# A change to a kernel

A Trainium2 kernel in Tile. Each change is traced through the code before it is run; then its result is given, and at the end why.

## The inputs

From the reference program:

~~~python
D_MODEL = 1024
BATCH = 1
SEQ = 512
DEPTH = 1
GLA_HEADS = 4
GLA_DK = 128
GLA_DV = 256
GLA_GATE_RANK = 16
GLA_GATE_NORM = 16.0
GLA_CHUNK = 64
SWA_HEADS = 16
SWA_KV_HEADS = 4
SWA_HEAD_DIM = 64
SWA_WINDOW = 128
SWA_BLOCK = 128
ROPE_THETA = 500000.0
ROPE_DIM = SWA_HEAD_DIM // 4
PEER_HEADS = 8
PEER_NKEYS = 128
PEER_EXPERTS = PEER_NKEYS * PEER_NKEYS
PEER_QDIM = 256
PEER_TOPK = 16
PEER_TOKEN_BLOCK = 128
NORM_EPS = 1e-6
GLA_KW = GLA_HEADS * GLA_DK
GLA_VW = GLA_HEADS * GLA_DV
SWA_QW = SWA_HEADS * SWA_HEAD_DIM
SWA_KVW = SWA_KV_HEADS * SWA_HEAD_DIM
IN_SPLITS = (GLA_KW, GLA_KW, GLA_VW, GLA_VW, GLA_GATE_RANK, SWA_QW, SWA_KVW, SWA_KVW, D_MODEL, D_MODEL)
IN_WIDTH = sum(IN_SPLITS)
IN_SPLIT_POINTS = tuple(int(v) for v in np.cumsum(IN_SPLITS)[:-1])
kernel_name = 'hybrid_gla_swa_sink_peer'
_drawn_inputs = setup_inputs
def setup_inputs(seed: int = 0) -> dict:
    key = jax.random.key(seed)
    ks = jax.random.split(key, 17)
    f32 = jnp.float32
    nrm = lambda k, shape, scale: jax.random.normal(k, shape, f32) * scale
    return {
        'x': nrm(ks[0], (BATCH, SEQ, D_MODEL), 1.0),
        'norm_mix_g': 1.0 + nrm(ks[1], (DEPTH, D_MODEL), 0.02),
        'w_in': nrm(ks[2], (DEPTH, D_MODEL, IN_WIDTH), D_MODEL ** -0.5),
        'w_gk2': nrm(ks[3], (DEPTH, GLA_GATE_RANK, GLA_KW), GLA_GATE_RANK ** -0.5),
        'b_gk': nrm(ks[4], (DEPTH, GLA_KW), 0.1),
        'gla_norm_g': 1.0 + nrm(ks[5], (DEPTH, GLA_DV), 0.02),
        'q_norm_g': 1.0 + nrm(ks[6], (DEPTH, SWA_HEAD_DIM), 0.02),
        'k_norm_g': 1.0 + nrm(ks[7], (DEPTH, SWA_HEAD_DIM), 0.02),
        'attn_sinks': nrm(ks[8], (DEPTH, SWA_HEADS), 0.1),
        'w_branch_a': nrm(ks[9], (DEPTH, GLA_VW, D_MODEL), GLA_VW ** -0.5),
        'w_branch_b': nrm(ks[10], (DEPTH, SWA_QW, D_MODEL), SWA_QW ** -0.5),
        'w_out': nrm(ks[11], (DEPTH, D_MODEL, D_MODEL), D_MODEL ** -0.5),
        'norm_ffn_g': 1.0 + nrm(ks[12], (DEPTH, D_MODEL), 0.02),
        'w_peer_q': nrm(ks[13], (DEPTH, D_MODEL, PEER_HEADS * PEER_QDIM), D_MODEL ** -0.5),
        'peer_sub_keys': nrm(ks[14], (DEPTH, PEER_HEADS, 2, PEER_NKEYS, PEER_QDIM // 2), (PEER_QDIM // 2) ** -0.5),
        'peer_u': nrm(ks[15], (DEPTH, PEER_EXPERTS, D_MODEL), D_MODEL ** -0.5),
        'peer_v': nrm(ks[16], (DEPTH, PEER_EXPERTS, D_MODEL), D_MODEL ** -0.5),
    }
def setup_inputs(seed=0):
    import zlib
    import numpy as np
    out = dict(_drawn_inputs(seed))
    spreads = {}
    factors = {'norm_mix_g': 3.965,
     'b_gk': 4.169,
     'gla_norm_g': 8.0,
     'q_norm_g': 8.0,
     'k_norm_g': 8.0,
     'attn_sinks': 8.0,
     'norm_ffn_g': 8.0,
     'w_peer_q': 3.943,
     'peer_sub_keys': 3.952,
     'peer_u': 4.374,
     'peer_v': 3.92}
    for name, (base, spread) in spreads.items():
        noise = np.random.default_rng([zlib.crc32(name.encode()), seed]).standard_normal(out[name].shape)
        drawn = base * np.exp(spread * noise) if base else spread * noise
        out[name] = __import__('jax').numpy.asarray(drawn.astype(out[name].dtype))
    for name, factor in factors.items():
        out[name] = (out[name] * factor).astype(out[name].dtype)
    return out
~~~

## The kernel

This version passes the check below. Parts that the changes do not touch are left out, as marked.

~~~python
from contextlib import ExitStack
import numpy as np
import concourse.bass as bass
import concourse.tile as tile
from concourse import mybir
from concourse._compat import with_exitstack
F32 = mybir.dt.float32
F32R = mybir.dt.float32r
BF = mybir.dt.bfloat16
I32 = mybir.dt.int32
U32 = mybir.dt.uint32
AF = mybir.ActivationFunctionType
OP = mybir.AluOpType
AX = mybir.AxisListType
PSUM = bass.MemoryType.PSUM
DRAM = bass.MemoryType.DRAM
D = 1024
T = 512
NT = 4
KB = 8
EPS = 1e-6
NEG = -1e30
SM = dict(gmix=(0, 8), gffn=(8, 16), glag=(16, 18), bgk=(18, 22), qg=(22, 86), kg=(86, 150),
          sink=(150, 166), cos=(166, 198), sin=(198, 230))
NSM = 230
WB = (2, 3)
NGA = 5
NXU = 3
RS = (4, 7, 8, 10, 11, 11, 12, 12, 13, 13, 14, 14, 15, 15, 16, 16, 17, 17, 18, 18, 19, 19, 20, 20, 21, 21, 22, 22)
POOLLO = 8
DS = (1, 3, 5, 7, 9, 11, 13, 16)
LO = ((0, 2, 16, 0), (2, 2, 8, 32), (4, 4, 4, 48), (8, 8, 1, 64))
GH = [[f"gk{h}", f"gq{h}", f"gv{h}", f"gv{h}"] for h in range(4)]
UNITS = (["skv"] * 4 + ["glr"] + ["sq"] * 8 + ["gr"] * 8 + ["gb"] * 8
         + GH[0] + GH[1] + ["wb"] * WB[0] + GH[2] + ["wb"] * (WB[1] - WB[0]) + GH[3] + ["wb"] * (8 - WB[1])
         + ["ga"] * NGA + ["wa", "ga"] * (8 - NGA) + ["wa"] * NGA + ["wo"] * 8 + ["wpq"] * 16)
NB = 128
N0 = 92
NRP = 11
NOO = 4
AHEAD = 3
LEAD = 23
TAIL = 3
SLACK = 3.0
DUTY = 0.97
# ... lines 46 to 52 stand in the diff
XP_ = XG * XR
TG = 128 + XG
TB = 128 - XG
TD = T - TG
CT, CL = 32, 32
NGR = (TD - 128) // 4
NCT = (TD - 128 - CL) // CT
GA, GB = NCT * 4 * CT, (1 + 128 // CL) * 4 * CL
GO = GA + 4 * CL
assert NCT * CT + CL == TD - 128
CQ = CT // 4
PIECES = [(0, GA, 0, NCT * CT, CT), (GA, GA + GB, NCT * CT, TD, CL)] if CL < CT else [(0, GA + GB, 0, TD, CT)]
PHASES = [(0, N0), (N0, N0 + 20), (N0 + 20, NB)]
DENSE = [(kind, b) for lo, hi in PHASES for kind in "UV" for b in range(lo, hi)]
@with_exitstack
def tile_block(ctx, tc, xT, wst, smalls, wgk2, keysT, uT, vv, uv_rows, out):
    nc = tc.nc
    ctx.enter_context(tc.manual_schedule())
    P = ctx.enter_context(tc.tile_pool(name="keep", bufs=1, side="left"))
    PS = ctx.enter_context(tc.tile_pool(name="psum", bufs=1, space=PSUM))
    sF = ctx.enter_context(ExitStack())
    F = sF.enter_context(tc.tile_pool(name="front", bufs=1, side="right"))
    xt = F.tile([128, KB, T], F32, name="xt", tag="gr")
    sm = P.tile([128, NSM], F32, name="sm")
    nc.sync.dma_start(sm, smalls)
    def S(n):
        return sm[:, SM[n][0]:SM[n][1]]
    ones = F.tile([128, 128], F32, name="ones")
    nc.vector.memset(ones, 1.0)
    eps = P.tile([128, 1], F32, name="eps")
    nc.vector.memset(eps, EPS)
    jp = F.tile([128, 128], I32, name="jp")
    nc.gpsimd.iota(jp, pattern=[[1, 128]], base=0, channel_multiplier=-1)
    ident = P.tile([128, 128], F32, name="ident")
    nc.vector.tensor_scalar(ident, jp, 0.0, None, op0=OP.is_equal)
    DR = ctx.enter_context(tc.tile_pool(name="scratch", bufs=1, space=DRAM))
    g3 = DR.tile([NB // 4 * 128 * 512, 1], F32, name="g3")
    zero = F.tile([128, 128], F32, name="zero")
    nc.gpsimd.memset(zero, 0.0)
    zq = [0]
    def zero_fill():
        if zq[0] < 16:
            nc.sync.dma_start(g3.rearrange("(n p a b) c -> n p a (b c)", n=16, p=128, b=128)[zq[0]],
                              zero[:, None, :].to_broadcast([128, 8, 128]))
            zq[0] += 1
    class Stream:
        def __init__(self, nraw, nsp, ahead):
            self.src, self.raw, self.hi, self.sp = [], {}, {}, {}
            self.nraw, self.nsp, self.ahead = nraw, nsp, ahead
            self.nd = self.nh = self.ns = 0
            self.lo_eng = lambda u: nc.gpsimd
            self.defer, self.goal, self.more = False, 0, 0
        def tile(self, tag, dt, u, n):
            k = u - len(UNITS)
            if k >= 0 and k % (n + 1) == n:
                return Dn.tile([128, 1024], dt, name=f"{tag}{u}", tag=tag + "x", bufs=1)
            return P.tile([128, 1024], dt, name=f"{tag}{u}", tag=tag, bufs=n)
# ... lines 110 to 141 left out
    for i in range(len(UNITS)):
        st.src.append(wst[i])
    if uT is not None:
        for kind, b in DENSE:
            st.src.append(uT[b] if kind == "U" else vv[b])
# ... lines 147 to 163 left out
    def proj(w, act, n=T, c0=0, bank=None, each=None):
        whi, wlo = w
        ahi, alo = act
        ps = bank if bank is not None else mbank()
        whi = whi.rearrange("p (k c) -> p k c", k=KB)
        wlo = wlo.rearrange("p (k c) -> p k c", k=KB)
        for kb in range(KB):
# ... lines 171 to 173 left out
            if each is not None:
                each()
        return ps
    def tproj(w, act, banks, kb0, kk, N, first, last, each=None):
# ... lines 178 to 180 left out
        for k in range(kk):
            kb = kb0 + k
            for t in range(NT):
                if each is not None:
# ... lines 185 to 201 left out
    W = sW.enter_context(tc.tile_pool(name="swa", bufs=1, side="left"))
# ... lines 203 to 265 left out
    def heads_norm(raw, nt, t, g):
# ... lines 267 to 269 left out
        r4 = raw.rearrange("p t (h d) -> p t h d", d=64)
# ... lines 271 to 280 left out
        rotate(r4, [x[:, t:t + nt] for x in (cos, sin, cos, sin)], nt, nh)
    def rotate(r4, tabs, nt, nh):
        x1, x2 = r4[:, :, :, 0:8], r4[:, :, :, 8:16]
# ... lines 284 to 293 left out
    def q_prep(c):
# ... lines 295 to 298 left out
        r4 = raw.rearrange("p t (h d) -> p t h d", d=64)
# ... lines 300 to 313 left out
        for t in range(0, NT, 2):
            nc.vector.tensor_tensor(r4[:, t:t + 2], r4[:, t:t + 2], rr[:, 8 * t:8 * t + 16].rearrange(
                "p (t h) -> p t h", h=8)[:, :, :, None].to_broadcast([128, 2, 8, 64]), OP.mult)
        yield 4
        rotate(r4, [qrot[:, i] for i in range(4)], NT, 8)
# ... lines 319 to 344 left out
    def swa():
        st_ = {}
        def a(i):
# ... lines 348 to 375 left out
            for j in range(4):
                nc.scalar.activation(p[:, j], m[:, j], AF.Exp, bias=nm[:, j:j + 1], accum_out=den[:, j:j + 1])
# ... lines 378 to 425 left out
    side = []
    def step(n=1):
        for _ in range(n):
            while side:
                try:
                    next(side[0])
                    break
                except StopIteration:
                    side.pop(0)
    def flush():
        while side:
            step()
    wait = [0]
    def tick():
        wait[0] -= 1
        while wait[0] <= 0 and side:
            try:
                wait[0] += next(side[0]) or 4
            except StopIteration:
                side.pop(0)
        wait[0] = max(wait[0], 0)
    side.append(x_norm())
    def evac(dst, src, t, dve=None):
        if t % 2 if dve is None else dve:
# ... lines 450 to 452 left out
    banks = [mbank() for _ in range(NT)]
# ... lines 454 to 459 left out
    side.append(k_prep())
# ... lines 461 to 483 left out
    side.append(decay())
    for c in range(2):
        banks = [mbank() for _ in range(NT)]
# ... lines 487 to 491 left out
        side.append(q_prep(c))
# ... lines 493 to 495 left out
    def gr_act(d):
        fill.append(lambda: nc.scalar.activation(gb[:, d], gr[:, d], AF.Tanh, scale=0.5))
        late.append(d)
# ... lines 499 to 504 left out
    for d in range(8):
        w = unit("gr")
        if d == NR:
            flush()
            gb = F.tile([128, KB, T], F32, name="gb", tag="gb")
            side.append(swa())
# ... lines 511 to 519 left out
    for d in range(8):
# ... lines 521 to 526 left out
        (fill.append if st.defer else lambda f: f())(lambda d=d: nc.scalar.activation(gb[:, d], gb[:, d], AF.Tanh, scale=0.5))
# ... lines 528 to 533 left out
    G = sG.enter_context(tc.tile_pool(name="gla", bufs=1, side="right"))
    oT = F.tile([128, 8, T], F32, name="oT", tag="A16")
    am = []
    for i in range(2):
        a_ = G.tile([128, NT, 128], F32, name=f"am{i}")
        nc.gpsimd.memset(a_, 0.0)
        am.append(a_)
    qk, vh = {}, {}
    def rr_step(n=1):
        for _ in range(n):
            if side:
                g = side.pop(0)
                try:
                    next(g)
                    side.append(g)
# ... lines 549 to 557 left out
    def gla_units(h):
# ... lines 559 to 565 left out
        banks = [mbank()[:, :256] for _ in range(NT)]
# ... lines 567 to 576 left out
    def gla(h):
# ... lines 578 to 631 left out
        for t in range(3):
# ... lines 633 to 637 left out
            stt.append(n)
# ... lines 639 to 650 left out
        for eb in range(2):
            s_ = G.tile([128, T], F32, name="gsq", tag="gt", bufs=3)
            nc.scalar.activation(s_, oT[:, 2 * h + eb], AF.Square)
            sqs.append(s_)
# ... lines 655 to 673 left out
    for _ in gla_units(0):
        pass
    side.append(gla(0))
    for _ in gla_units(1):
        rr_step(1)
    for _ in wb_units(range(0, WB[0])):
        rr_step(1)
    side.append(gla(1))
    for _ in gla_units(2):
        rr_step(1)
    for _ in wb_units(range(WB[0], WB[1])):
        rr_step(1)
    side.append(gla(2))
    for _ in gla_units(3):
        rr_step(1)
    side.append(gla(3))
    for _ in wb_units(range(WB[1], 8)):
# ... lines 691 to 718 left out
    M = sM.enter_context(tc.tile_pool(name="merge", bufs=1, side="right"))
# ... lines 720 to 743 left out
    XP = ctx.enter_context(tc.tile_pool(name="xtok", bufs=1, side="left"))
# ... lines 745 to 751 left out
    RA = sR.enter_context(tc.tile_pool(name="work", bufs=1, side="left"))
# ... lines 753 to 815 left out
    vt, it, w1, w2 = slot(name="vals"), slot(U32, "idx"), slot(name="w1"), slot(name="w2")
# ... lines 817 to 848 left out
        top16([(best[:, t, h], posu[:, t, h], cdt[h % 2][:, t], c2t[t]) for t in range(NT)])
    for hp in range(17):
        if hp < 16:
            w = unit("wpq")
            ps = proj(w, XU if hp < NXU else XN)
            if hp == 0:
                xn_hi(0)
            if hp < NXU:
                nc.vector.tensor_tensor(qpt[hp], ps, rb, OP.mult)
            else:
                nc.scalar.copy(qpt[hp % 2], ps)
            qps[hp] = qpt[hp if hp < NXU else hp % 2]
            if hp == 0:
                for kb in range(1, KB):
                    xn_hi(kb)
                    xn_lo(kb - 1)
                xn_lo(KB - 1)
        if hp:
            scores(hp - 1)
        if hp % 2 and hp >= 3:
            cands((hp - 3) // 2)
        if hp == NXU - 1:
            for hf in range(4):
                xtok_fill((xtok, xtk2)[hf // 2], hf // 2 * 128, (128, XP_)[hf // 2], hf % 2)
            nc.sync.dma_start(x2d, xtk2[0:XP_, :])
            sF.close()
            Dn = ctx.enter_context(tc.tile_pool(name="dense", bufs=1, side="right"))
            R = sR.enter_context(tc.tile_pool(name="route", bufs=1, side="left"))
            gate = R.tile([128, NT, 8, 16], F32, name="gate")
            best = gate
            idf = R.tile([128, NT, 2, 16, 8], BF, name="idf")
            idd = R.tile([128, NT, 16, 8], BF, name="idd")
            iof = R.tile([128, 128], F32, name="iof")
            nc.gpsimd.iota(iof, pattern=[[1, 128]], base=0, channel_multiplier=0, allow_small_or_imprecise_dtypes=True)
            qb = Dn.tile([128, 4096], F32, name="qb", tag="gbuf", bufs=2)
            qpt = [qb[:, i * T:(i + 1) * T] for i in range(2)]
            kys = qb[:, 2 * T:2 * T + 2048].rearrange("p (a b) -> p a b", b=128)
            nc.sync.dma_start(kys[:, NXU - 1:], keysT[:, NXU - 1:])
            ky.update({i: kys[:, i] for i in range(NXU - 1, 16)})
        if hp == 9:
            c16 = R.tile([128, 16, 8], BF, name="c16")
            clo = R.tile([128, 16, 8], BF, name="clo")
            for c_, steps in ((c16, ((0, 16, 1, 0),)), (clo, LO)):
                for a0, na, st_, b0 in steps:
                    nc.gpsimd.iota(c_[:, a0:a0 + na], pattern=[[st_, na], [0, 8]], base=b0, channel_multiplier=0,
                                   allow_small_or_imprecise_dtypes=True)
    cands(7)
    gd = DR.tile([NB // 4, 128, GO], F32, name="gd")
    hs = DR.tile([N0 // 2 - NRP, 128, 2 * TD], F32, name="hs")
    eidx, eid2 = [misc[:, a:b].bitcast(I32) for a, b in ((0, 128), (384, 384 + XS))]
    wgt, hd, wgt2, hd2 = [misc[:, a:b] for a, b in ((128, 256), (256, 384), (384 + XS, 384 + 2 * XS),
                                                    (384 + 2 * XS, 384 + 3 * XS))]
    def tree(dst, m):
        for n in (1, 2, 4):
            nc.vector.tensor_tensor(m[:, 0::2 * n], m[:, 0::2 * n], m[:, n::2 * n], OP.add)
            if n < 4:
# ... lines 905 to 910 stand in the diff
    def positions():
        pf = posu.rearrange("p t h k -> p (t h k)")
        sl = [slot(dt, "pt_") for dt in (F32, F32, U32)]
        i3, i1, q, q2, m = sl[0][:, 0:512], sl[0][:, 512:], sl[1][:, 0:512], sl[1][:, 512:], sl[2][:, 0:512]
        nc.vector.tensor_scalar(i3, pf, 64.0, 0.75, OP.is_ge, OP.mult)
        nc.vector.tensor_scalar(i1, pf, 32.0, None, OP.is_ge)
        nc.vector.scalar_tensor_tensor(q, pf, 48.0, i3, OP.is_ge, OP.add)
        yield
        nc.vector.scalar_tensor_tensor(q2, q, 0.5, i1, OP.mult, OP.add)
        nc.vector.tensor_scalar(m, q2, -8.0, 15.0, OP.mult, OP.add)
        nc.vector.tensor_tensor(m, m, pf, OP.bitwise_and)
        nc.vector.tensor_copy(kh(pbf[:, 1]), m.rearrange("p (t h k) -> p t k h", t=NT, h=8))
    def eq_mult(t, sd):
        eq = R.tile([128, 16, 128], BF, name="eq", tag="eq", bufs=1)
        e4 = eq.rearrange("p a (k h) -> p a k h", h=8)
        pk = pb[:, sd, t].rearrange("p (k h) -> p k h", h=8)
        nc.vector.tensor_tensor(e4, pk[:, None].to_broadcast([128, 16, 16, 8]),
                                (c16 if sd else clo)[:, :, None, :].to_broadcast([128, 16, 16, 8]),
                                OP.is_equal if sd else OP.is_ge)
        ix = idf[:, t, 1] if sd else idd[:, t]
        nc.vector.tensor_tensor(e4, e4, ix[:, :, None, :].to_broadcast([128, 16, 16, 8]), OP.mult)
        return eq
    def decode(t):
        ij = R.tile([128, 2, 128], F32, name="ij", tag="ij", bufs=2)
        for sd in range(2):
            eq = eq_mult(t, sd)
            yield
            yield from tree(ij[:, sd], eq)
        gf = gate[:, t].rearrange("p h k -> p k h")
        if t == 0:
            nc.vector.scalar_tensor_tensor(eidx, ij[:, 0], 128.0, ij[:, 1], OP.mult, OP.add)
# ... lines 942 to 948 stand in the diff
        gk = eg[:, 1]
        nc.vector.tensor_copy(gk.rearrange("p (k h) -> p k h", h=8), gf)
        if t == 1:
            nc.vector.scalar_tensor_tensor(eg[:, 0].bitcast(I32), ij[:, 0], 128.0, ij[:, 1], OP.mult, OP.add)
            def copy(r):
                n = min(XS, 128 - r * XS)
                nc.sync.dma_start(misc[r * XG:(r + 1) * XG, 384:384 + 2 * XS].rearrange("p (s k) -> p s k", s=2)[:, :, 0:n],
                                  eg[0:XG, :, r * XS:r * XS + n])
            gout.extend([lambda r=r: copy(r) for r in range(XR)])
        yield
        p = PS.tile([128, 3, 128], F32, name="ijp", tag="PT")
        for i, s_ in enumerate((ij[:, 0], ij[:, 1], gk)):
            nc.tensor.transpose(p[:, i], s_, ident)
        ijg = R.tile([128, 3, 128], F32, name="ijg", tag="ijg", bufs=2)
        nc.scalar.copy(ijg, p)
# ... lines 964 to 972 stand in the diff
        tf = R.tile([128, 4], F32, name="tf")
        nc.vector.tensor_copy(tf[:, 0:2], tk[:, 0:2])
        nc.vector.scalar_tensor_tensor(tf[:, 2:3], tf[:, 1:2], 3.0, tf[:, 0:1], OP.mult, OP.add)
        nc.vector.tensor_copy(r4, ij[:, 0])
        nc.vector.tensor_scalar(r4, r4, 3, None, OP.bitwise_and)
# ... lines 978 to 1003 stand in the diff
    def xfer(us):
        dma[0] += us / DUTY
    def onehot(n):
        t, t0 = divmod(TG + 4 * n, 128)
        ijg = ijgs[t]
        o = slot(F32, "oh").rearrange("p (s k x) -> p s k x", s=2, k=4)
        nc.vector.tensor_tensor(o[:, 0], iof[:, None, :].to_broadcast([128, 4, 128]),
                                ijg[:, 1, t0:t0 + 4][:, :, None].to_broadcast([128, 4, 128]), OP.is_equal)
        for k in range(4):
            nc.vector.tensor_scalar(o[:, 1, k], iof, ijg[:, 0, t0 + k:t0 + k + 1], ijg[:, 2, t0 + k:t0 + k + 1],
                                    OP.is_equal, OP.mult)
        hot[n] = o
    def gmm(n):
        c, q = divmod(n, CQ)
        if gout:
            gout.pop(0)()
        if q == 0:
            gbs[c] = Dn.tile([128, 128, CT if c < NCT else CL], F32, name="gbuild", tag="gbuf", bufs=2)
        o = hot.pop(n)
        p = PS.tile([128, 4, 128], F32, name="gp", tag=("M2", "M3", "O")[n % 3])
        for k in range(4):
            nc.tensor.matmul(p[:, k], o[:, 0, k], o[:, 1, k], start=True, stop=True)
        nc.scalar.copy(gbs[c].rearrange("p i t -> p t i")[:, q * 4:q * 4 + 4, :], p)
        if q == CQ - 1 or n == NGR - 1:
            g = gbs.pop(c).rearrange("p (q i) t -> p q (i t)", i=4)
            o0, o1 = c * 4 * CT, min((c + 1) * 4 * CT, GO)
            def put(x):
                nc.sync.dma_start(gd[x:x + 4, :, o0:o1].rearrange("q j x -> j q x"), g[:, x:x + 4])
                xfer(0.9)
            gout.extend([lambda x=x: put(x) for x in range(0, 32, 4)])
    def route():
        b32 = gate.rearrange("p t h k -> p (t h) k")
        for i in range(2):
            for sd in range(2):
                nc.scalar.copy(idf[:, :, sd, :, 4 * i:4 * i + 4], idx[i][:, :, sd::2, :].rearrange("p t h a -> p t a h"))
        nc.scalar.copy(idd[:, :, 0], idf[:, :, 0, 0])
        nc.vector.tensor_tensor(idd[:, :, 1:16], idf[:, :, 0, 1:16], idf[:, :, 0, 0:15], OP.subtract)
        yield
        mx = R.tile([128, 32], F32, name="gmax")
        nc.vector.tensor_copy(mx, b32[:, :, 0])
        nc.vector.tensor_tensor(b32, b32, mx[:, :, None].to_broadcast([128, 32, 16]), OP.subtract)
        nc.scalar.activation(b32, b32, AF.Exp)
        nc.vector.tensor_copy(kh(pbf[:, 0]), posu.rearrange("p t h k -> p t k h"))
        pos_ = positions()
        next(pos_)
        dve[0] += 4.5
        yield
# ... lines 1051 to 1068 stand in the diff
            next(d1)
            dve[0] += c
            yield
# ... lines 1072 to 1085 stand in the diff
            yield
        dec = None
        for i in range(NGR):
            t = (TG + 4 * i) // 128 + 1
            k = i - (128 * (t - 1) - TG) // 4 if t > 2 else i
            if t < NT - 1 and k in DS:
                if k == DS[0]:
                    dec = decode(t)
                next(dec, None)
                dve[0] += 1.15
            if i + AHEAD < NGR:
                onehot(i + AHEAD)
                dve[0] += 1.62
            gmm(i)
            pe[0] += 0.896
            yield
    late, early, used, acc2 = [False], [0], [-1], []
    nxt, born = [], {}
    sel = XP.tile([128, XG], F32, name="sel")
    nc.gpsimd.tensor_tensor(sel, ident[:, 0:XG], ident[:, XG:2 * XG], OP.add)
    for r in range(2, XR):
        nc.gpsimd.tensor_tensor(sel, sel, ident[:, r * XG:(r + 1) * XG], OP.add)
    nc.gpsimd.memset(misc[:, 384:384 + 2 * XS], 0.0)
    pend = []
    def gates():
        for h, w in pend:
            nc.scalar.activation(h, h, AF.Gelu)
            nc.scalar.activation(h, h, AF.Copy, scale=w)
        pend.clear()
    def gather():
        slots = [("v", s_) for s_ in range(128)] + [("y", s_) for s_ in range(XS)]
        n_ = len(slots)
        use = {"v": (128, hd, wgt, eidx), "y": (XP_, hd2, wgt2, eid2)}
        xs_ = {"v": xtok}
        acc = {"v": XP.tile([128, D], F32, name="accv", tag="xtk2")}
        nc.sync.dma_start(acc["v"], x1s[:, 0])
        rows, grp, n = {}, None, 0
        def issue(k):
            nonlocal grp, n
            while n < min(n_, k + (3 if late[0] else 2)):
                for i in range(min(2 if late[0] else 1, n_ - n)):
                    if late[0]:
                        if i == 0:
                            grp = Dn.tile([128, 2, 2 * D], F32, name="rows", tag="gbuf", bufs=2)
                        rows[n] = grp[:, i]
                    else:
                        rows[n] = R.tile([128, 2 * D], F32, name="row", tag="er", bufs=2)
                        early[0] = n + 1
                    ix = use[slots[n][0]][3]
                    nc.gpsimd.indirect_dma_start(
                        out=rows[n], out_offset=None, in_=uv_rows,
                        in_offset=bass.IndirectOffsetOnAxis(ap=ix[:, slots[n][1]:slots[n][1] + 1], axis=0))
                    n += 1
                    pool[0] += 1.5
                    born[n - 1] = max(pe[0], pool[0])
                    xfer(2.54)
# ... lines 1142 to 1144 left out
        for k in range(n_ + 1):
            if k:
                gates()
                kind, s_ = slots[k - 1]
                m, h_, w_, _ = use[kind]
# ... lines 1150 to 1164 left out
            if k == 112:
                xs_["y"] = Lt.tile([128, D], F32, name="xtk3")
                nc.sync.dma_start(xs_["y"][0:XP_, :], x2d)
            if k < n_:
                kind, s_ = slots[k]
                m, h_, w_, _ = use[kind]
                cur, hc = rows[k][0:m, 0:D], h_[0:m, s_:s_ + 1]
                nc.vector.scalar_tensor_tensor(cur, cur, 1.0, xs_[kind][0:m, :], OP.mult, OP.mult, accum_out=hc)
                pend.append((hc, w_[0:m, s_:s_ + 1]))
                if late[0]:
                    gates()
                dve[0] += 1.22
                used[0] = k
                nxt.clear()
                yield
        acc2.append(acc["y"])
    ring, gts, wrs, ws, accs = {}, {}, {}, {}, {}
    later, two = [], [None]
    def get(kind, b):
        assert DENSE[pos[0] - base] == (kind, b)
        pos[0] += 1
        xfer(1.27)
        return st.get(pos[0] - 1)
    def h_step(b, each=None):
        w = get("U", b)
        if b < N0 and b % 4 < 2:
            if b % 2 == 0:
                two[0] = PS.tile([128, 2, 512], F32, name="hp2", tag="S2")
            bank = two[0][:, b % 2]
        else:
            bank = PS.tile([128, 512], F32, name="hp", tag=f"M{b % 2}")
        ps = proj(w, XN, n=TD, c0=TG, bank=bank, each=each)
        p = b // 2
        spill = NRP <= p < N0 // 2
        if b % 2 == 0:
            if spill:
                ring[p] = Dn.tile([128, 2, TD], F32, name="hw", tag="hw", bufs=2)
            else:
                ring[p] = Dn.tile([128, 2, TD], F32, name="ring", tag="ring", bufs=NRP)
        gates()
        nc.scalar.activation(ring[p][:, b % 2], ps[:, :TD], AF.Gelu)
        pe[0] += 24 * (TD / 2400 + 0.014)
        if spill and b % 2:
            nc.scalar.dma_start(hs[p - NRP], ring.pop(p).rearrange("p i t -> p (i t)"))
            xfer(0.9)
        for f in later[:2]:
            f()
        del later[:2]
    def h_load(p):
        if NRP <= p < N0 // 2:
            ring[p] = Dn.tile([128, 2, TD], F32, name="ring", tag="ring", bufs=NRP)
            nc.sync.dma_start(ring[p].rearrange("p i t -> p (i t)"), hs[p - NRP])
            xfer(0.9)
    def g_load(q, eng=nc.sync):
        g = Lt.tile([128, GA + GB], F32, name="gt", tag="gt", bufs=2)
        eng.dma_start(g[:, 0:GO], gd[q])
# ... lines 1221 to 1227 stand in the diff
        c0 = p % 2 * 2
        g, h = gts[p // 2], ring.pop(p)
        wr = Lt.tile([128, 2, TD], F32, name="wr", tag="wr", bufs=2)
        for x0, x1, t0, t1, ct in PIECES:
            nc.vector.tensor_tensor(wr[:, :, t0:t1].rearrange("p i (c t) -> p i c t", t=ct),
                                    h[:, :, t0:t1].rearrange("p i (c t) -> p i c t", t=ct),
                                    g[:, x0:x1].rearrange("p (c i t) -> p i c t", i=4, t=ct)[:, c0:c0 + 2], OP.mult)
        dve[0] += (4 * TD + 150 + 150 * len(PIECES)) / 960
        hi = Lt.tile([128, 2, TD], F32R, name="wh", tag="wh", bufs=3)
        nc.scalar.copy(hi, wr)
        wrs[p] = (wr, hi)
    def w_b(p):
        wr, hi = wrs.pop(p)
        lo = Lt.tile([128, 2, TD], F32R, name="wl", tag="wl", bufs=2)
        nc.vector.tensor_tensor(lo, wr, hi.bitcast(F32), OP.subtract)
        for i in range(2):
            ws[2 * p + i] = (hi[:, i], lo[:, i])
    def v_mm(c, b, w, first, last):
        vh_, vl_ = w
        hi, lo = ws[b]
        cs = slice(c * 128, (c + 1) * 128)
        for i, (v_, a) in enumerate(((vh_, hi), (vh_, lo), (vl_, hi))):
            nc.tensor.matmul(accs[c][:, 0:TD], v_[:, cs], a, start=(first and i == 0), stop=(last and i == 2))
    def v_step(b, first, last):
        w = get("V", b)
        for c in range(8) if first else range(7, -1, -1):
            v_mm(c, b, w, first, last)
        ws.pop(b)
        pe[0] += 24 * (TD / 2400 + 0.014)
    base = len(UNITS)
    def lo_eng(u):
        if u - base < POOLLO:
            return nc.gpsimd
        dve[0] += 1.142
        return nc.vector
    st.lo_eng, st.more = lo_eng, 1
    r_ = route()
    per = [NGR / (N0 - LEAD - TAIL - 6) / KB]
    due = [0.0]
    def feed():
        due[0] += per[0]
        while due[0] >= 1:
            due[0] -= 1
            if next(r_, 0) == 0:
                per[0] = 0.5
                if gout:
                    gout.pop(0)()
    def pump():
        for x in (dve, dma, pool):
            x[0] = max(x[0], pe[0] - SLACK)
        for _ in range(2):
            if side and max(dve[0], dma[0], pool[0] - (0 if late[0] else POOLQ)) < pe[0] + SLACK:
                if nxt and not late[0] and pe[0] < born[nxt[0]] + LAND:
                    break
                u = used[0]
                step()
                if used[0] > u:
                    break
    def sum_phase(ph):
        def add(c, src):
            nc.vector.tensor_tensor(yT[:, c], yT[:, c], src, OP.add)
            dve[0] += 0.47
        if ph:
            ev = Lt.tile([128, 2, TD], F32, name="ev", tag="wr", bufs=2)
        for c in (7, 6):
            if ph:
                nc.scalar.copy(ev[:, 7 - c], accs[c][:, 0:TD])
                later.append(lambda c=c: add(c, ev[:, 7 - c]))
            else:
                nc.scalar.copy(yT[:, c], accs[c][:, 0:TD])
        for c in range(5, -1, -1):
            a = accs[c][:, 0:TD]
            later.append(lambda c=c, a=a: add(c, a) if ph else nc.scalar.copy(yT[:, c], a))
    def finish(c):
        z = yT[:, c]
        nc.vector.tensor_tensor(z, z, accs[c][:, 0:TD], OP.add)
        def tr():
            p = PS.tile([128, 4, 128], F32, name="yt", tag=BANKS[c])
            cs = slice(c * 128, (c + 1) * 128)
            for t in range(1, NT):
                n = TB if t == 1 else 128
                a = 128 * t - TG + 128 - n
                nc.tensor.transpose(p[0:n, t], z[:, a:a + n], ident)
            nc.vector.tensor_tensor(xr[0:TB, 1, cs], xr[0:TB, 1, cs], p[0:TB, 1], OP.add)
            nc.vector.tensor_tensor(xr[:, 2:4, cs], xr[:, 2:4, cs], p[:, 2:4], OP.add)
            if c % 4 == 0:
                ch = slice(c * 128, (c + 4) * 128)
                for t in range(1, NT):
                    n = TB if t == 1 else 128
# ... lines 1317 to 1323 stand in the diff
                w_a(b0 // 2)
                w_b(b0 // 2)
                w_a(b0 // 2 + 1)
            h_step(b, feed if LEAD <= b < N0 - GL else None)
            if b == RS[0]:
# ... lines 1329 to 1336 stand in the diff
                while early[0]:
                    step()
                sR.close()
                Lt = ctx.enter_context(tc.tile_pool(name="late", bufs=1, side="right"))
                yT = Lt.tile([128, 8, TD], F32, name="yT")
            if b == N0 - GL:
                assert next(r_, 0) == 0
                while gout:
                    gout.pop(0)()
# ... lines 1346 to 1358 stand in the diff
        big = PS.tile([128, 2, 512], F32, name="oacc", tag="S2")
        for c, tg in enumerate(BANKS):
            accs[c] = big[:, c] if c < 2 else PS.tile([128, 512], F32, name="oa", tag=tg)
        end = b1 == NB
        for b in range(b0, b1 - 2 if end else b1):
            p = b // 2
            if not ph and b % 2 == 0 and p:
                h_load(p - 1 + NRP)
            if b % 4 == 1 and b // 4 + 2 < NB // 4:
                g_load(b // 4 + 2)
            if b % 2 and p + 2 < b1 // 2:
                w_a(p + 2)
            pump()
            if b % 2 == 0 and p + 1 < b1 // 2:
                w_b(p + 1)
            v_step(b, b == b0, b == b1 - 1)
            pump()
            if b == NB - 6:
                flush()
                xr = Dn.tile([128, 4, D], F32, name="xr", tag="gbuf", bufs=2)
                nc.sync.dma_start(xr[0:TB, 1], x1s[XG:, 1])
                nc.sync.dma_start(xr[0:XG, 0], x1s[0:XG, 1])
                nc.sync.dma_start(xr[:, 2:4], x1s[:, 2:4])
        if not end:
            sum_phase(ph)
    wl_ = [get("V", NB - 2), get("V", NB - 1)]
    trs = []
    for c in range(7, -1, -1):
        for i in range(2):
            v_mm(c, NB - 2 + i, wl_[i], False, i == 1)
        trs.append(finish(c))
        if len(trs) > 2:
            trs.pop(0)()
        if c == 3:
            for hf in range(2):
                ch = slice(hf * 512, (hf + 1) * 512)
                ps = PS.tile([128, 512], F32, name="xo", tag=f"M{1 - hf}")
                nc.tensor.matmul(ps[0:XG, :], sel[0:XP_, :], acc2[0][0:XP_, ch], start=True, stop=True)
                nc.vector.tensor_tensor(xr[0:XG, 0, ch], xr[0:XG, 0, ch], ps[0:XG, :], OP.add)
            nc.sync.dma_start(out[128:TG, :], xr[0:XG, 0])
    for f in trs:
        f()
def layout(inputs):
    f = np.float32
    A = {k: np.asarray(v) for k, v in inputs.items()}
    x = A["x"][0]
    win = A["w_in"][0]
    o = np.cumsum([0, 512, 512, 1024, 1024, 16, 1024, 256, 256, 1024, 1024])
    gq, gk, gv, gr, _, sq, sk, sv, ga, gb = [win[:, o[j]:o[j + 1]] for j in range(10)]
    heads = []
    for b in range(8):
        h = 8 * (b // 4) + b % 4
        heads += [h, h + 4]
    cols = np.concatenate([np.arange(h * 64, h * 64 + 64) for h in heads])
    sq = sq[:, cols]
    def ws(w):
# ... lines 1415 to 1428 left out
    for u in UNITS:
        wst.append(parts[u][n.get(u, 0)])
# ... lines 1431 to 1452 left out
def kernel(**inputs):
# ... lines 1454 to 1457 left out
    for name, a in layout(inputs).items():
        arrays[f"in_{name}_dram"] = a
        args.append(nc.dram_tensor(f"in_{name}_dram", a.shape, mybir.dt.from_np(a.dtype), kind="ExternalInput").ap())
    args.append(nc.dram_tensor("out_0_dram", (T, D), F32, kind="ExternalOutput").ap())
# ... lines 1462 to 1465 left out
~~~

## The check

Each version is built for the chip and then run in the instruction-level simulator with its race detector on. The run must end, and the outputs must be finite and agree with the reference within bounds. A version can fail by a data race, a semaphore race, a deadlock, NaN or inf, wrong values, a read of memory that it has not written, or a refusal by the build. The simulator fills memory that was never written with NaN and refuses most reads of bytes that still belong to an earlier tile. Tile gives a tile its slot at its first write; tiles of one tag take their slots in the order in which the code first writes them, while other ready work may be reordered; a deadlock over slots is found when the kernel is built. The race detector takes semaphore waits and drains, with what follows from them, as order. Queue order serves between TensorE's matmuls and transposes, except in the row-tile case below; on another engine it does not order a compute instruction's write after an earlier compute instruction's read, whatever the distance. It also counts as data races, when nothing orders them, two engines on one PSUM bank and 32-partition quadrant, reads included; two matmuls from different row tiles of one tiling mode into one bank and quadrant; and two Pool instructions in which different Q7 cores both read or both write the same 16 partitions, the cores being counted from each operand's start partition. A wait on an engine's compute instruction covers its earlier compute instructions. Most reads of SBUF or PSUM bytes last written under another tensor's name are refused, padding included.

## Change 1, to the kernel above

~~~diff
--- before.py
+++ after.py
@@ -46,7 +46,6 @@
 LAND = 10.0
 POOLQ = 6.0
 GL = 4
-HD = (3, 2, 2, 3, 2, 2, 2, 0, 0)
 XG = 32
 XR = 128 // XG
 XS = -(-128 // XR)
@@ -905,6 +904,7 @@
                 yield
         nc.vector.tensor_tensor(dst, m[:, 0], m[:, 8], OP.add)
     pb = R.tile([128, 2, NT, 128], BF, name="pb")
+    w3g = R.tile([128, 128], F32, name="w3g")
     pbf = pb.rearrange("p s t x -> p s (t x)")
     def kh(v):
         return v.rearrange("p (t k h) -> p t k h", t=NT, h=8)
@@ -942,7 +942,7 @@
             nc.vector.tensor_copy(wgt.rearrange("p (k h) -> p k h", h=8), gf)
             return
         if t == 3:
-            nc.vector.tensor_copy(w3.rearrange("p (k h) -> p k h", h=8), gf)
+            nc.vector.tensor_copy(w3g.rearrange("p (k h) -> p k h", h=8), gf)
             place(ij)
             return
         eg = R.tile([128, 2, 128], F32, name="eg", tag="eg")
@@ -964,9 +964,10 @@
         ijgs[t] = ijg
     addr = XP.tile([128, 128], I32, name="addr")
     w3 = XP.tile([128, 128], F32, name="w3")
-    scs, heads = [], [[] for _ in range(8)]
+    keys, scs, sums, done = [], [], [], []
     def place(ij):
-        r4 = R.tile([128, 128], I32, name="r4")
+        f = R.tile([128, 128], F32, name="pf")
+        r4 = f.bitcast(I32)
         tk = R.tile([128, 4], I32, name="tk")
         nc.gpsimd.iota(tk[:, 0:1], pattern=[[0, 1]], base=0, channel_multiplier=1)
         nc.vector.tensor_scalar(tk[:, 1:2], tk[:, 0:1], 128 - CL, None, OP.bitwise_and)
@@ -978,26 +979,28 @@
         a = ij[:, 1]
         nc.vector.scalar_tensor_tensor(a, ij[:, 0], 32.0, a, OP.mult, OP.add)
         nc.vector.tensor_scalar(a, a, 512.0, tf[:, 2:3], OP.mult, OP.add)
-        f = R.tile([128, 128], F32, name="pf")
         nc.vector.tensor_copy(f, r4)
-        nc.vector.scalar_tensor_tensor(addr, f, CL - 16384.0, a, OP.mult, OP.add)
-    def scatter(h, k):
-        c = k * 8 + h
+        nc.vector.scalar_tensor_tensor(a, f, CL - 16384.0, a, OP.mult, OP.add)
+        nc.vector.tensor_copy(addr, a)
+        keys.extend((a, f))
+    def total(c):
+        k, same = keys
+        nc.vector.scalar_tensor_tensor(same, k, k[:, c:c + 1], w3g, OP.is_equal, OP.mult, accum_out=w3[:, c:c + 1])
+        dve[0] += 0.4
+    def scatter(c):
         nc.gpsimd.nop()
         i = nc.gpsimd.indirect_dma_start(
             out=g3, out_offset=bass.IndirectOffsetOnAxis(ap=addr[:, c:c + 1], axis=0), in_=w3[:, c:c + 1],
-            in_offset=None, compute_op=OP.add).ins
-        tc.declare_no_dep(i, group=f"head{h}", reason="a token's experts differ within a head")
-        tc.add_to_no_dep_group(f"head{h}", i)
-        heads[h].append(i)
-        if h and k == 0:
-            after(i, h - 1)
-        pool[0] += 2.3
-        xfer(0.33)
-    def after(i, h):
-        for o in heads[h]:
+            in_offset=None).ins
+        tc.declare_no_dep(i, group="places", reason="a place is only ever written with one value")
+        tc.add_to_no_dep_group("places", i)
+        done.append(i)
+        pool[0] += 1.6
+        xfer(0.25)
+    def after(i):
+        for o in done:
             tc.add_manual_dep(i, o.name, mybir.DependencyInfo(mybir.DependencyClass.Sync, mybir.DependencyReason.DATA),
-                              reason="the same place can be another head's")
+                              reason="reads what they write")
     ijgs, hot, gbs = {}, {}, {}
     pe, dve, dma, pool = [0.0], [0.0], [0.0], [0.0]
     gout = []
@@ -1051,18 +1054,18 @@
         next(pos_, None)
         dve[0] += 3.5
         yield
-        d3 = decode(3)
+        d0 = decode(0)
         for c in (2.4, 0.9, 0.5, 2.7, 0.9, 0.5):
-            next(d3)
+            next(d0)
             dve[0] += c
             yield
         ss = R.tile([128, 32], F32, name="gsum")
         nc.vector.tensor_reduce(ss, b32, AX.X, OP.add)
         nc.vector.reciprocal(ss, ss)
         nc.vector.tensor_tensor(b32, b32, ss[:, :, None].to_broadcast([128, 32, 16]), OP.mult)
-        next(d3, None)
-        dve[0] += 4.5
-        scs.extend((h, k) for h in range(8) for k in range(16))
+        next(d0, None)
+        dve[0] += 2.0
+        side.append(gather())
         yield
         d1 = decode(1)
         for c in (2.4, 0.9, 0.5, 2.7, 0.9, 0.5):
@@ -1072,14 +1075,15 @@
         next(d1)
         dve[0] += 0.8
         yield
-        d0 = decode(0)
+        d3 = decode(3)
         for c in (2.4, 0.9, 0.5, 2.7, 0.9, 0.5):
-            next(d0)
+            next(d3)
             dve[0] += c
             yield
-        next(d0, None)
-        dve[0] += 0.5
+        next(d3, None)
+        dve[0] += 2.5
         next(d1, None)
+        sums.extend(range(128))
         for i in range(AHEAD):
             onehot(i)
             dve[0] += 1.62
@@ -1221,7 +1225,7 @@
         i = eng.dma_start(g[:, GO:], g3.rearrange("(q p x) c -> q p (x c)", p=128, x=512)[q]).ins
         if q == 0:
             assert not scs
-            after(i, 7)
+            after(i)
         xfer(1.8)
         gts[q] = g
     def w_a(p):
@@ -1317,7 +1321,6 @@
                     nc.sync.dma_start(out[(t + 1) * 128 - n:(t + 1) * 128, ch], xr[0:n, t, ch])
         return tr
     BANKS = ("S2", "S2", "PT", "O", "M2", "M3", "M0", "M1")
-    b_s = NB
     for ph, (b0, b1) in enumerate(PHASES):
         for b in range(b0, b1):
             if b == b1 - 1:
@@ -1329,8 +1332,6 @@
                 dve[0] = 27.0
             for _ in range(RS.count(b)):
                 next(r_)
-            if b == RS[-1]:
-                side.append(gather())
             if b == N0 - TAIL - 4:
                 late[0] = True
             if b == N0 - TAIL - 1:
@@ -1346,13 +1347,16 @@
                 g_load(0, nc.gpsimd)
                 g_load(1, nc.gpsimd)
             pool[0] = max(pool[0], pe[0] - SLACK)
-            if scs:
-                b_s = min(b_s, b)
-                k = HD[(b - b_s) % len(HD)]
-                for x in scs[:k]:
-                    scatter(*x)
-                del scs[:k]
-            if b >= RS[-1]:
+            for c in scs:
+                scatter(c)
+            scs.clear()
+            if sums:
+                n = round(len(sums) / max(N0 - GL - 2 - b, 1) + (b % 2 - 0.5) / 2)
+                for c in sums[:n]:
+                    total(c)
+                scs.extend(sums[:n])
+                del sums[:n]
+            if b >= RS[0]:
                 pump()
         while later:
             later.pop(0)()
~~~

### Trace

1. The diff, in order.
 - `HD` is removed.
 - `w3g` [128,128] F32 is added in R.
 - `decode(3)` writes `w3g` instead of `w3`.
 - `place` makes `r4` a bitcast of `pf`, computes the place in `a`, copies it to `addr` and stores `keys`.
 - `total(c)` is new and writes column c of `w3`.
 - `scatter(c)` drops `compute_op=OP.add`. All scatters share one no-dep group, "places", and the per-head `after` is gone.
 - `route` decodes token tiles 0, 1, 3 instead of 3, 1, 0. `gather()` is appended inside it.
 - `g_load(0)` waits for all of `done`.
 - The block loop drives `sums` and `scs`, and `pump` runs from `RS[0]`.

2. Space in R: `w3g` adds 512 bytes per partition, and the separate `r4` of 512 bytes goes. The net change is zero.

3. `place`: does `r4` alias `f` safely? `tensor_copy(r4, ij[:, 0])` writes the bytes, the bitwise AND is in place, and `tensor_copy(f, r4)` reads int32 and writes fp32 at identical addresses. Source and destination coincide exactly rather than partly overlap, and all operands belong to one tensor. Expert (i,j) gives (32i+j)·512 + token part − (i%4)·16352. That equals (i//4)·65536 + j·512 + (i%4)·32 + token part, all exact integers below 2^24. The float key therefore identifies a place exactly.

4. `total(c)`: `k` and the pointer scalar `k[:, c:c+1]` are F32 in SBUF, `w3g` is F32, and the dump goes to `same`, the dead `f`. `accum_out=w3[:, c:c+1]` sums the selected weights, the form `gather` already uses. Two equal keys select the same set in the same order, so their columns hold equal totals. The values are right without accumulation.

5. Does `keys[0]`, a view of an `ij` tile with `bufs=2`, survive? The `ij` tiles are first written as d0, d1, d3, then decode(2). The third follows d0's last read. The fourth takes d1's slot after its transposes. No fifth exists: in the NGR loop `t < NT - 1` admits only t=2. The key tile stays until R closes.

6. `route` yields: 3 before d0, 6 in d0 (total 9), one after normalising (10), 6 in d1 (16), one after `next(d1)` (17), 6 in d3 (23), then three one-hots (26). `RS` has 28 entries. The tenth resume is at b=13, where d0 finishes `eidx` and normalised `wgt` before `side.append(gather())`. The twenty-fourth is at b=20, where d3 finishes and `sums.extend(range(128))` runs after `w3g` and `keys` exist. `next(d1, None)` precedes `onehot(0)`, which reads `ijgs[1]`.

7. Do sums and scatters finish before `assert not scs`? At b=20, 128/66−0.25 rounds to 2 totals. Around the middle the rate stays near two. At b=85 the divisor is 1 and +0.25 rounds to the whole remainder. Its scatters are issued at b=86. At b=88 both lists are empty, when R closes and `g_load(0)` runs.

8. Can the earlier gather reach `if k == 112`, which needs `Lt`, before b=88? A block costs 3.856 of PE time, one row 2.54/0.97=2.62 of modelled DMA time, and weights take 1.31 per block. From b=13 to 88 are 75 blocks. Even 2.5 of DMA room per block gives about 72 rows plus slack, below 112. `Lt` exists in time. The index copies for the "y" slots come from `gout`, drained by b=88, and k=112 precedes slot 128.

9. Does starting `gather` early build a wait cycle? A gather on Pool waits for a row released by an earlier DVE instruction. The `tk` iota follows in program order and DVE waits for it afterwards. Every edge points backwards. `accv` reuses `xtk2`, last read by the `x2d` DMA at hp=2. Lines 1142-1144 and 1150-1164 are left out.

10. Reads of g3: `g_load(0)` on Pool waits for every scatter in `done`. `g_load(1)` is issued behind it on the same sequencer, after those waits. `g_load(2)` reuses a `gt` slot released by readers of q=0. The reads are ordered after the writes.

11. Writes of g3 against each other: is every overlapping pair ordered? Old code waited at the first scatter of head h on all sixteen of head h−1. Only same-head scatters ran together, and their places differ. New code puts all 128 into "places" and adds no edge between them. The columns are c = k·8+h, so neighbours are eight different heads.

12. Can two heads of one token choose the same expert? Nothing in `setup_inputs` makes the heads' choices disjoint. With independent choices, 28 head pairs × 16·16 / 16384 is about 0.44 coincidences per token, some 56 over 128 tokens. Such a pair writes the same four bytes of g3 from two DMAs. About 12 % have columns less than eight apart, so even a limited window in flight would probably contain a few.

13. Does something else order them? Each scatter waits for its `w3` column from DVE, which says nothing about a neighbouring scatter landing. Pool issue order is not completion order: the Trainium skill's DMA page says two DMAs through one engine are not ordered, nothing orders DMAs across the 16 engines, and the completion semaphore is the available ordering. The `nop` is no completion wait. Gather waits concern other DMAs and do not cover the scatters issued just before.

14. Equal values make the bytes in g3 right either way, but the detector's stated criterion is unordered access to the same memory. The old kernel passing with concurrent same-head scatters fits a detector that looks at actual addresses. It could also fit one that honours the declared group, which would let this version through; the printed lines do not decide that.

15. Weighing: build, space, numeric values, tile lifetimes and the final read of g3 close. What remains is the set of unordered duplicate writes to g3 across heads, formerly closed by `after(i, h - 1)`. They appear with these random inputs before any output comparison. The forecast is a reported data race in DRAM, tempered by the possibility that the no-dep declaration is honoured.

Verdict before the run: it fails with a data race (chance of passing: 45 in 100).

### Result

The version failed with a data race.

~~~text
RaceCondition: Single-core race (core 0)
WRITE(g3_79) without proper synchronization with prior op WRITE(g3_79) that updates DMASW6_49 to 16, but this WRITE only waited on DMASW6_49 >= 0. Both are SDMA packets (numbered per (queue, engine) ring, over the whole run, in the order their producers registered them): prior is packet #6 on SWDGE queue 0 (qPoolDynamic) engine 10; current is packet #8 on SWDGE queue 0 (qPoolDynamic) engine 10: same ring (engine 10), but no packet from #6 up to (not including) #8 carries DMB or WB, and a bit on the later packet itself orders nothing before it. Remedy: DMB or WB on the earlier packet (or one be [cut]
Prior Instruction I-6422 :  PL DMACopy wait:S[DVE_49]>=1059 out=[dt.float32@g3_79_set:[[1, 2097152], [1, 1]]] in=[dt.float32@w3_5484_set+2:[[128, 128], [1, 1]], dt.int32@addr_5483_set+2:[[128, 128], [1, 1]], R[Pool_last_index_6420]] queue=qPoolDynamic mode=Copy oob_is_err=True cce_op=AluOpType.bypass single_packet=False ant_dge_precooked=False  update:S[DMASW6_49]+=16
Current Instruction I-6465 :  PL DMACopy wait:S[DVE_49]>=1074 out=[dt.float32@g3_79_set:[[1, 2097152], [1, 1]]] in=[dt.float32@w3_5484_set+4:[[128, 128], [1, 1]], dt.int32@addr_5483_set+4:[[128, 128], [1, 1]], R[Pool_last_index_6463]] queue=qPoolDynamic mode=Copy oob_is_err=True cce_op=AluOpType.bypass single_packet=False ant_dge_precooked=False  update:S[DMASW0_49]+=16
~~~

## Trying a fix

Step 11 found this. Prior I-6422 (w3 +2, packet #6) is head 2's column, current I-6465 (+4, packet #8) head 4's; the current waits only for DMASW6_49 >= 0. Head-major issue with a completion wait at each head's first column restores the missing order.

~~~diff
--- before.py
+++ after.py
@@ -993,6 +993,8 @@
             out=g3, out_offset=bass.IndirectOffsetOnAxis(ap=addr[:, c:c + 1], axis=0), in_=w3[:, c:c + 1],
             in_offset=None).ins
-        tc.declare_no_dep(i, group="places", reason="a place is only ever written with one value")
-        tc.add_to_no_dep_group("places", i)
+        tc.declare_no_dep(i, group=f"head{c % 8}", reason="a token's experts differ within a head")
+        tc.add_to_no_dep_group(f"head{c % 8}", i)
+        if c < 8:
+            after(i)
         done.append(i)
         pool[0] += 1.6
@@ -1001,5 +1003,5 @@
         for o in done:
             tc.add_manual_dep(i, o.name, mybir.DependencyInfo(mybir.DependencyClass.Sync, mybir.DependencyReason.DATA),
-                              reason="reads what they write")
+                              reason="writes or reads a place that they can write")
     ijgs, hot, gbs = {}, {}, {}
     pe, dve, dma, pool = [0.0], [0.0], [0.0], [0.0]
@@ -1084,5 +1086,5 @@
         dve[0] += 2.5
         next(d1, None)
-        sums.extend(range(128))
+        sums.extend(k * 8 + h for h in range(8) for k in range(16))
         for i in range(AHEAD):
             onehot(i)
~~~

Columns 0 to 7 now each open a head, and that scatter waits for every scatter in done; the other fifteen follow it on Pool. Within a head the places differ, so every duplicate pair is ordered. Totals do not depend on column order, and all new waits point backwards, so no cycle arises. The remaining risk is a later fault, in the earlier gather or lines left out, that the first race hid. Chance of passing: 85 in 100.

The patched version passed the check.

The run confirms that head-major scatters with a completion wait at each head's first column pass; it was not run on a chip. This cures the fault and keeps plain writes, totals and the early gather, but gives up overlap between heads. "The current waits only for DMASW6_49 >= 0" is too narrow: I-6465 also waits for `S[DVE_49]>=1074`. The group and reason texts were not tested alone.

## Why change 1 failed

A no-dep declaration removes Tile's wait and gives no order. By the message, two writes in one ring, with no completion wait between them, are in order only if the earlier packet or one between them carries a barrier bit, and the Trainium skill's DMA page leaves the completion semaphore as the order between DMAs. Before the change, `if h and k == 0: after(i, h - 1)` supplied it. By the code the two writes of such a pair would leave the same bytes in either order, so what is shown is the checker's objection and not a wrong value: equal keys sum the same `w3g` columns in the same order, both plain writes carry one value, and `g_load(0)` waits for all of `done` (not run).

The trace in hindsight. The forecast was right. Steps 11 to 13 decided it, and they hold. Recounted: 28·256/16384 is 0.4375 a token, 56 over 128 tokens; about 12 % of such pairs lie under eight columns apart; 128/66 − 0.25 rounds to 2; the tenth resume is at b=13 and the twenty-fourth at b=20. The result settles the doubt of step 14: the declared group does not excuse the pair. In the patched version neighbouring same-head scatters still carry no completion waits on each other and pass, which fits a detector that compares actual addresses. Step 9 left lines 1142-1144 and 1150-1164 open, and step 8 rested on modelled times. The patched version keeps the early gather and passes, so `Lt` existed when `k == 112` came, the build found no deadlock over slots, and the check found no fault in those lines.

To carry over. When a change drops the semaphore edges between scatters because duplicates now carry equal values, check whether two unordered DMAs can still name the same bytes: a no-dep declaration and equal data give no order, and the checker reports the pair.
